# A change to a kernel

A Trainium2 kernel in raw Bass for eight cores. Each change is traced through the code before it is run; then its result is given, and at the end why.

## The inputs

From the reference program:

~~~python
D_MODEL = 1024
BATCH = 8
SEQ = 2048
DEPTH = 2
PLE_DIM = 256
HEAD_DIM = 64
DA_HEADS = 4
DA_V = 2 * HEAD_DIM
DA_QK = DA_HEADS * 2 * HEAD_DIM
DA_WIDTH = DA_HEADS * DA_V
MLA_HEADS = 8
MLA_NOPE = 64
MLA_ROPE = 32
MLA_V = 64
MLA_Q_RANK = 256
MLA_KV_RANK = 128
MLA_WIDTH = MLA_HEADS * MLA_V
SW_HEADS = 8
SW_KV_HEADS = 2
SW_GROUP = SW_HEADS // SW_KV_HEADS
SW_WINDOW = 128
SW_WIDTH = SW_HEADS * HEAD_DIM
N_BRANCHES = 3
REL_BUCKETS = 32
REL_MAX_DIST = 128
BIAS_HEADS = DA_HEADS + SW_HEADS
Q_BLOCK = 128
ROPE_THETA = 10000.0
EPS = 1e-6
NEG = -1e30
IN_SIZES = (DA_QK, DA_QK, DA_WIDTH, DA_WIDTH,
            MLA_Q_RANK, MLA_KV_RANK, MLA_ROPE, MLA_WIDTH,
            SW_HEADS * HEAD_DIM, SW_KV_HEADS * HEAD_DIM, SW_KV_HEADS * HEAD_DIM, SW_WIDTH,
            N_BRANCHES * D_MODEL)
IN_TOTAL = sum(IN_SIZES)
def setup_inputs(seed: int = 0) -> dict:
    key = jax.random.key(seed)
    ks = jax.random.split(key, 24)
    f32 = jnp.float32
    def nrm(k, shape, scale):
        return jax.random.normal(k, shape, f32) * scale
    def gain(k, shape):
        return 1.0 + 0.05 * jax.random.normal(k, shape, f32)
    start = jax.random.randint(ks[2], (BATCH, 1), 0, 4096, dtype=jnp.int32)
    positions = start + jnp.arange(SEQ, dtype=jnp.int32)[None, :]
    return {
        "x": nrm(ks[0], (BATCH, SEQ, D_MODEL), 1.0),
        "p": nrm(ks[1], (DEPTH, BATCH, SEQ, PLE_DIM), 1.0),
        "positions": positions,
        "rel_bias": nrm(ks[3], (REL_BUCKETS, BIAS_HEADS), 0.3),
        "norm_pre": gain(ks[4], (DEPTH, D_MODEL)),
        "norm_post": gain(ks[5], (DEPTH, D_MODEL)),
        "w_in": nrm(ks[6], (DEPTH, D_MODEL, IN_TOTAL), D_MODEL ** -0.5),
        "da_lambda": nrm(ks[7], (DEPTH, 4, HEAD_DIM), 0.1),
        "da_subln": gain(ks[8], (DEPTH, DA_V)),
        "mla_q_norm": gain(ks[9], (DEPTH, MLA_Q_RANK)),
        "mla_w_qb": nrm(ks[10], (DEPTH, MLA_Q_RANK, MLA_HEADS * (MLA_NOPE + MLA_ROPE)), MLA_Q_RANK ** -0.5),
        "mla_kv_norm": gain(ks[11], (DEPTH, MLA_KV_RANK)),
        "mla_w_kvb": nrm(ks[12], (DEPTH, MLA_KV_RANK, MLA_HEADS * (MLA_NOPE + MLA_V)), MLA_KV_RANK ** -0.5),
        "sw_sinks": nrm(ks[13], (DEPTH, SW_HEADS), 0.5),
        "w_br_a": nrm(ks[14], (DEPTH, DA_WIDTH, D_MODEL), DA_WIDTH ** -0.5),
        "w_br_b": nrm(ks[15], (DEPTH, MLA_WIDTH, D_MODEL), MLA_WIDTH ** -0.5),
        "w_br_c": nrm(ks[16], (DEPTH, SW_WIDTH, D_MODEL), SW_WIDTH ** -0.5),
        "w_out": nrm(ks[17], (DEPTH, D_MODEL, D_MODEL), D_MODEL ** -0.5),
        "w_ple_gate": nrm(ks[18], (DEPTH, D_MODEL, D_MODEL), D_MODEL ** -0.5),
        "w_ple_proj": nrm(ks[19], (DEPTH, PLE_DIM, D_MODEL), PLE_DIM ** -0.5),
    }
~~~

## The kernel

This version passes the check below. Parts that the changes do not touch are left out, as marked.

~~~python
import math
import numpy as np
import ml_dtypes
import concourse.bass as bass
import concourse.mybir as mybir
from concourse.ap import AP
from concourse.bass_utils import run_bass_kernel_spmd
F32 = mybir.dt.float32
BF16 = mybir.dt.bfloat16
I32 = mybir.dt.int32
U8 = mybir.dt.uint8
AF = mybir.ActivationFunctionType
ALU = mybir.AluOpType
AX = mybir.AxisListType
S_ = 2048
D_ = 1024
NT = 16
NL = 2
EPS = 1e-6
BIG = 1e30
IN_TOTAL = 7328
OFF = dict(a_q=0, a_k=512, a_v=1024, a_z=1536, b_lat=2048, b_z=2464,
           c_q=2976, c_k=3488, c_v=3616, c_z=3744, g=4256)
SCB = 96.0 ** -0.5
class Sem:
    def __init__(self, nc, name, seen):
        self.h = nc.alloc_semaphore(name)
        self.n = 0
        self.table = {}
        self.seen = seen.get(name, {})
        self.name = name
    def mark(self, *key, by=1):
        self.n += by
        self.table[key] = self.n
        return by
    def at(self, *key):
        return self.seen.get(key, 1)
def tile_of(st, s):
    return 8 + s // 2 if s % 2 == 0 else s // 2
C_HEADS = [0, 4, 1, 5, 2, 6, 3, 7]
JOBS = ([("a", hd, s) for hd in range(4) for s in range(16)]
        + [("b", hd, s) for hd in range(8) for s in range(16)]
        + [("c", hd, s) for hd in C_HEADS for s in range(4)])
NJ = len(JOBS)
NA = 64
NB = 128
def pieces(job):
    st, hd, s = job
    if st == "c":
        return [(0, 0, 1024)]
    n = (tile_of(st, s) + 1) * 128
    return [(m, c0, min(1024, n - c0)) for c0 in range(0, n, 1024) for m in range(2 if st == "a" else 1)]
def four(*k):
    return [k + (i,) for i in range(4)]
def eight(*k):
    return [k + (i,) for i in range(8)]
UNITS = {
# ... lines 58 to 72 left out
FIRST = [("aq", 0, i) for i in range(4)] + [("ak", 0, i) for i in range(4)]
def spread():
    after = {}
    heads = []
    for st, hd, s in JOBS:
        if (st, hd) not in heads:
# ... lines 79 to 100 left out
AFTER = spread()
LAG = 4
DUE = {n_ + LAG: [n_] for n_ in range(NJ)}
NSLOT = NJ + LAG + 4
RING = [(nm, hd) for hd in range(4) for nm in ("aq", "ak")] + [("cv",), ("ck",)] + [("cq", g) for g in range(4)]
NRING = 3
ZSEQ = [(nm, half) for nm in ("az", "bz", "cz") for half in range(2)]
def ring_key(u):
    return u[:-1] if u[:-1] in RING else None
def emit(seen):
    nc = bass.Bass("TRN2", target_bir_lowering=False)
    def DI(name, shape, dt):
        return nc.dram_tensor(name, list(shape), dt, kind="ExternalInput")
# ... lines 114 to 136 left out
    out_d = nc.dram_tensor("out", [S_, D_], F32, kind="ExternalOutput")
    scr_d = nc.dram_tensor("scr", [12, 383], F32, kind="Internal")
    bc_d = nc.dram_tensor("bc_scr", [128, 2 * 8 * 256], BF16, kind="Internal")
    xs_d = nc.dram_tensor("x_scr", [S_, D_], F32, kind="Internal")
    u_d = nc.dram_tensor("u_scr", [12, 128, S_], BF16, kind="Internal")
    ARENA = 212736
    arena = nc.alloc_sbuf_tensor("arena", [128, ARENA], U8)
    top = [0]
    def alloc(shape, dt, el):
        n = int(np.prod(shape))
        off = top[0]
        top[0] += (n * el + 63) // 64 * 64
        assert top[0] <= ARENA, ("SBUF overflow", top[0])
        return view(off, shape, dt, el)
    def view(off, shape, dt, el):
        n = int(np.prod(shape))
        a = arena[:, off:off + n * el].bitcast(dt)
        if len(shape) == 2:
            a = a.rearrange("p (a b) -> p a b", b=shape[1])
        elif len(shape) == 3:
            a = a.rearrange("p (a b c) -> p a b c", b=shape[1], c=shape[2])
        return a
    def f32(*shape): return alloc(shape, F32, 4)
    def b16(*shape): return alloc(shape, BF16, 2)
    def i32(*shape): return alloc(shape, I32, 4)
    def vf32(off, *shape): return view(off, shape, F32, 4)
    def vb16(off, *shape): return view(off, shape, BF16, 2)
    ps_t = nc.alloc_psum_tensor("ps", [128, 8, 512], F32)
    def PS(b, n=512): return ps_t[:, b, 0:n]
    def PSP(b): return ps_t[:, b:b + 2, :].rearrange("p a b -> p (a b)")
    def bcast_row(handle, off, n):
        return AP(handle, off, [[0, 128], [1, n]])
    sems = []
    def sem(name):
        s = Sem(nc, name, seen)
        sems.append(s)
        return s
# ... lines 174 to 189 left out
    s_wv = sem("dma_weights_v")
    s_wz = sem("dma_weights_z")
    s_wl = sem("dma_weights_latent")
    s_wu = sem("dma_weights_latent_up")
    s_S = sem("scores")
    s_T = sem("scores_in_sbuf")
    s_P = sem("probs")
    s_W = sem("probs_merged")
    s_PT = [sem("dma_probs_transposed_%d" % i) for i in range(4)]
    s_V = sem("pv_done")
    s_O = sem("o_copied")
    s_Od = sem("u_bc")
    s_pj = sem("projected")
    s_ev = sem("projection_copied")
    s_post = sem("projection_finished")
    s_pw = sem("pool_step")
    s_st = sem("latent_squares")
    s_rl = sem("latent_rstd")
    s_lT = [sem("dma_latent_transposed_%d" % i) for i in range(2)]
# ... lines 209 to 245 left out
    ident = b16(128)
# ... lines 247 to 286 left out
    SB = [f32(2048), f32(2048), f32(1024), f32(1024)]
# ... lines 288 to 293 left out
    UB = [vb16(o_v + 16384 + 4096 * p, NT, 128) for p in range(2)]
    o_y = top[0]
    PB = [b16(2048), b16(2048), b16(1024), b16(1024)]
    PT = [b16(16, 128), b16(16, 128), b16(8, 128), b16(8, 128)]
# ... lines 298 to 301 left out
    WR = [b16(8, 128) for _ in range(NRING)]
    o_tr = top[0]
    TR = [[f32(512), f32(512)], [f32(512), f32(512)]]
# ... lines 305 to 333 left out
    WG = [b16(8, 3, 128), b16(8, 3, 128)]
    WB = [b16(4, 3, 128), b16(4, 3, 128)]
# ... lines 336 to 352 left out
    G2 = PSP(4)
    P2 = PSP(6)
    def lam_init(l): return 0.8 - 0.6 * math.exp(-0.3 * l)
    def slot4(n):
        return (0, 2, 1, 3)[n % 4]
    def s_slots(n):
        if JOBS[n][0] == "a":
            return (0, 1) if n % 2 == 0 else (2, 3)
        return (slot4(n),)
    def wait_turned(h, l, n):
        if n >= 4:
            h.wait_ge(s_PT[n % 4].h, s_PT[n % 4].at(l, n - 4))
    def gate_of(st, hd):
        return (szC1 if st == "c" and hd >= 4 else szg[hd // 4]), (hd % 4) * 64
    def side_of(st, hd):
        return (hd // 2) % 2 if st == "b" else hd // 4
    def chunk_of(st, hd):
        return {"a": hd, "b": 4 + hd // 2, "c": 8 + hd // 2}[st]
    def d_col(n):
        return (n - NA) % 32 if JOBS[n][0] == "b" else (n % 8) * 4
    FILL = [[], []]
    for st_, hd_ in [("b", h_) for h_ in range(0, 8, 2)] + [("c", h_) for h_ in C_HEADS if h_ % 2 == 0]:
        FILL[side_of(st_, hd_)].append(chunk_of(st_, hd_))
    def units_before(n):
        out = []
        if n > 0:
            out += AFTER[(n - 1, len(pieces(JOBS[n - 1])) - 1)]
        if n < NJ:
            for p in range(len(pieces(JOBS[n])) - 1):
                out += AFTER[(n, p)]
        return out
    ALLU = FIRST + [u for n_ in range(NJ + 1) for u in units_before(n_)]
    UPOS = {u: i for i, u in enumerate(ALLU)}
    TMPU = [u for u in ALLU if u[0] in ("az", "bz", "cz", "lat", "kv", "bq")]
    TPOS = {u: i for i, u in enumerate(TMPU)}
    PAIR = {}
    np_ = 0
    for n_ in range(NJ):
        PAIR[n_] = 2 * (np_ % 2)
        np_ += len(pieces(JOBS[n_]))
    BAR = {}
    def stage_end(h, e, *dma):
        BAR[e] = BAR.get(e, 0) + 1
        for s in dma:
            h.wait_ge(s.h, s.n)
        h.drain().then_inc(s_bar.h, 1)
        h.wait_ge(s_bar.h, 5 * BAR[e])
    def pe_program(pe):
# ... lines 401 to 403 left out
        for hd in range(12):
# ... lines 405 to 408 left out
        for l in range(NL):
# ... lines 410 to 413 left out
            for c in range(8):
                wb = c % 2
                pe.wait_ge(s_w1[wb].h, s_w1[wb].at(l, c))
                for tb in range(4):
                    for br in range(3):
# ... lines 419 to 423 left out
                        for kc in range(4):
                            mm = pe.matmul(PS(pg + 1), WB[wb][:, kc, br, :], uT[:, br * 4 + kc, tb * 512:(tb + 1) * 512],
                                           start=kc == 0, stop=kc == 3)
                        mm.then_inc(s_g.h, s_g.mark(l, n))
                        n += 1
            stage_end(pe, "pe")
            def v_tile(t):
                if t >= 2:
                    pe.wait_ge(s_t1.h, s_t1.at(l, t - 2))
                for half in range(2):
                    for kc in range(8):
                        mm = pe.matmul(PS(2 * (t % 2) + half), y2[:, kc, t * 128:(t + 1) * 128], wout[:, kc, half * 512:(half + 1) * 512],
                                       start=kc == 0, stop=kc == 7)
                mm.then_inc(s_yo.h, s_yo.mark(l, t))
            def p_tile(t):
                if t > 0:
                    pe.wait_ge(s_tp.h, s_tp.at(l, t - 1))
                for half in range(2):
                    for kc in range(2):
                        mm = pe.matmul(PS(6 + half), pTl[:, kc, t * 128:(t + 1) * 128], wpp[:, kc, half * 512:(half + 1) * 512],
                                       start=kc == 0, stop=kc == 1)
                mm.then_inc(s_pp.h, s_pp.mark(l, t))
            pe.wait_ge(s_w2[0].h, s_w2[0].at(l))
            v_tile(0)
# ... lines 448 to 453 left out
            for t in range(NT):
# ... lines 455 to 457 left out
                for half in range(2):
                    for kc in range(8):
                        mm = pe.matmul(PS(4 + half), x1T[t % 3][:, kc, :], wpg[:, kc, half * 512:(half + 1) * 512], start=kc == 0, stop=kc == 7)
                mm.then_inc(s_pg.h, s_pg.mark(l, t))
                if t + 3 < NT:
                    v_tile(t + 3)
                if t + 1 < NT:
                    p_tile(t + 1)
            stage_end(pe, "pe")
    def pe_attention(pe, l):
        pair_free = {}
        o_free = {}
        piece_no = [0]
        def project(u):
            pos = UPOS[u]
            b = 6 + pos % 2
            kind = u[0]
            if pos >= 2:
                pe.wait_ge(s_ev.h, s_ev.at(l, ALLU[pos - 2]))
            ring = ring_key(u)
            if ring is not None and u[-1] == 0:
                slot = RING.index(ring) % NRING
                pe.wait_ge(s_wr[slot].h, s_wr[slot].at(l, ring))
            if kind in ("aq", "ak", "ck", "cq"):
                w = WR[RING.index(ring) % NRING]
                tb = u[-1]
                for kc in range(8):
                    mm = pe.matmul(PS(b), w[:, kc, :], hT[:, kc, tb * 512:(tb + 1) * 512], start=kc == 0, stop=kc == 7)
# ... lines 486 to 530 left out
            else:
                w = WR[RING.index(ring) % NRING]
                for t4 in range(4):
                    t = 4 * u[1] + t4
                    for kc in range(8):
                        mm = pe.matmul(PS(b)[:, t4 * 128:(t4 + 1) * 128], hT[:, kc, t * 128:(t + 1) * 128], w[:, kc, :],
                                       start=kc == 0, stop=kc == 7)
            mm.then_inc(s_pj.h, s_pj.mark(l, u))
        def scores(n, p):
            st, hd, s = JOBS[n]
# ... lines 541 to 543 left out
            if pair in pair_free:
                fs, fk = pair_free[pair]
                pe.wait_ge(fs.h, fs.at(*fk))
            if st == "c":
                kvh, g = hd // 4, hd % 4
                for half in range(2):
# ... lines 550 to 554 left out
                    for t2 in range(2):
# ... lines 556 to 559 left out
                        mm = pe.matmul(ps[:, t2 * 256 + lo:(t2 + 1) * 256], q, kr[0][kvh * 64:kvh * 64 + 64, k0:(i + 1) * 128],
                                       start=False, stop=True, skip_group_check=True)
                mm.then_inc(s_S.h, s_S.mark(l, n, p))
                pair_free[pair] = (s_P, (l, n))
                return
# ... lines 565 to 567 left out
            for half in range((w + 511) // 512):
# ... lines 569 to 573 left out
                if near < b:
                    if st == "a":
                        for part in range(2):
                            mm = pe.matmul(ps[:, near - a:b - a], ident, bA[:, part, hd, near - (i - 1) * 128:b - (i - 1) * 128],
                                           start=False, stop=True, skip_group_check=True)
                    else:
                        mm = pe.matmul(ps[:, near - a:b - a], ident, maskB[:, near - i * 128:b - i * 128],
                                       start=False, stop=True, skip_group_check=True)
            mm.then_inc(s_S.h, s_S.mark(l, n, p))
            pair_free[pair] = (s_T, (l, n, p))
        def product(n):
            st, hd, s = JOBS[n]
            bank = 4 + (n % 2 if st == "c" else (n // 4) % 2)
            if bank in o_free and (st == "c" or n % 4 == 0):
                fs, fk = o_free[bank]
                pe.wait_ge(fs.h, fs.at(*fk))
            pt = PT[slot4(n)]
            pe.wait_ge(s_PT[n % 4].h, s_PT[n % 4].at(l, n))
            if st == "a":
                i = tile_of(st, s)
                if hd == 0:
                    pe.wait_ge(s_ev.h, s_ev.at(l, ("av", i)))
                for j in range(i + 1):
                    mm = pe.matmul(PS(bank)[:, (n % 4) * 128:(n % 4 + 1) * 128], pt[:, j, :],
                                   v_all[hd // 2][:, j, (hd % 2) * 128:(hd % 2 + 1) * 128], start=j == 0, stop=j == i)
                o_free[bank] = (s_O, (l, n // 4))
            elif st == "b":
                i = tile_of(st, s)
                if s == 0:
                    pe.wait_ge(s_ev.h, s_ev.at(l, ("bv", hd // 2, 3)))
                for j in range(i + 1):
                    mm = pe.matmul(PS(bank)[:, (n % 4) * 64:(n % 4 + 1) * 64], pt[:, j, :],
                                   vB[hd // 2][:, j, (hd % 2) * 64:(hd % 2 + 1) * 64], start=j == 0, stop=j == i)
                o_free[bank] = (s_Od, (l, st, hd, s // 4))
            else:
                if hd == 0 and s == 0:
                    pe.wait_ge(s_cvp.h, s_cvp.at(l))
                k0 = (hd // 4) * 64
                for i4 in range(4):
                    i = 4 * s + i4
                    o = PS(bank)[:, i4 * 64:(i4 + 1) * 64]
                    pe.matmul(o, pt[:, 2 * i4, :], cvp[:, max(i - 1, 0), k0:k0 + 64], start=True, stop=False)
                    mm = pe.matmul(o, pt[:, 2 * i4 + 1, :], cv[:, i, k0:k0 + 64], start=False, stop=True)
                o_free[bank] = (s_Od, (l, st, hd, s))
            mm.then_inc(s_V.h, s_V.mark(l, n))
        for u in FIRST:
            project(u)
        for n in range(NSLOT):
            np_ = len(pieces(JOBS[n])) if n < NJ else 1
            for p in range(np_):
                if n < NJ:
                    st, hd, s = JOBS[n]
                    if p == 0 and s == 0:
                        if st == "a":
                            pe.wait_ge(s_ev.h, s_ev.at(l, ("ak", hd, 3)))
                        elif st == "b":
                            pe.wait_ge(s_qT[hd % 2].h, s_qT[hd % 2].at(l, hd))
                            pe.wait_ge(s_ev.h, s_ev.at(l, ("bk", hd, 3)))
                            if hd == 1:
                                pe.wait_ge(s_kr1.h, s_kr1.at(l))
                        else:
                            pe.wait_ge(s_ev.h, s_ev.at(l, ("cq", hd % 4, 3)))
                            if hd == 0:
                                pe.wait_ge(s_sk.h, s_sk.at(l, "set"))
                    scores(n, p)
                if p == 0:
                    for j in DUE.get(n, []):
                        product(j)
                if n < NJ:
                    for u in AFTER[(n, p)]:
                        project(u)
    def act_attention(act, l):
        def finish(u):
            kind = u[0]
            b = 6 + UPOS[u] % 2
            act.wait_ge(s_pj.h, s_pj.at(l, u))
            if u in TPOS and TPOS[u] >= 2:
                act.wait_ge(s_post.h, s_post.at(l, TMPU[TPOS[u] - 2]))
            if u in TPOS:
                ta, tb_ = TR[TPOS[u] % 2]
            if kind in ("aq", "cq"):
                ins = act.activation(out=qr[u[1] % 2][:, u[2] * 512:(u[2] + 1) * 512], in_=PS(b), func=AF.Copy, scale=-0.125)
            elif kind == "ak":
                ins = act.activation(out=kr[u[1] % 2][:, u[2] * 512:(u[2] + 1) * 512], in_=PS(b), func=AF.Copy)
            elif kind == "ck":
                ins = act.activation(out=kr[0][:, u[1] * 512:(u[1] + 1) * 512], in_=PS(b), func=AF.Copy)
            elif kind == "av":
                for pr_ in range(2):
                    ins = act.activation(out=v_all[pr_][:, u[1], :], in_=PS(b)[:, pr_ * 256:(pr_ + 1) * 256], func=AF.Copy)
            elif kind in ("az", "bz", "cz"):
                act.activation(out=ta, in_=PS(b), func=AF.Copy, scale=1.0 if kind == "az" else 0.5)
                ins = act.activation(out=tb_, in_=PS(b), func=AF.Tanh, scale=0.5)
            elif kind == "lat":
                t = u[1]
                if t > 0:
                    act.wait_ge(s_st.h, s_st.at(l, t - 1))
                act.activation(out=sqj[:, 0:256], in_=PS(b)[:, 0:256], func=AF.Square, accum_out=sql[:, t:t + 1])
                act.activation(out=sqj[:, 256:384], in_=PS(b)[:, 256:384], func=AF.Square, accum_out=sql[:, 16 + t:17 + t]
                               ).then_inc(s_st.h, s_st.mark(l, t))
                act.activation(out=krraw[:, t, :], in_=PS(b)[:, 384:416], func=AF.Copy)
                ins = act.activation(out=ta[:, 0:256], in_=PS(b)[:, 0:256], func=AF.Copy)
            elif kind == "kv":
                if u[1] == 0:
                    act.wait_ge(s_rl.h, s_rl.at(l))
                for t4 in range(4):
                    t = 4 * u[1] + t4
                    ins = act.activation(out=ta[:, t4 * 128:(t4 + 1) * 128], in_=PS(b)[:, t4 * 128:(t4 + 1) * 128], func=AF.Copy,
                                         scale=rsl[:, 16 + t:17 + t])
            elif kind == "bq":
                if u == ("bq", 0, 0):
                    act.wait_ge(s_uz.h, s_uz.at(l))
                ins = act.activation(out=ta[:, 0:384], in_=PS(b)[:, 0:384], func=AF.Copy)
            elif kind == "bk":
                if u[1] == 0 and u[2] == 0:
                    act.wait_ge(s_krT.h, s_krT.at(l))
                ins = act.activation(out=kr[u[1] % 2][0:64, u[2] * 512:(u[2] + 1) * 512], in_=PS(b)[0:64, :], func=AF.Copy)
            elif kind == "bv":
                ins = act.activation(out=vB[u[1]][:, 4 * u[2]:4 * u[2] + 4, :], in_=PS(b).rearrange("p (t a) -> p t a", a=128), func=AF.Copy)
            else:
                if u[1] == 0:
                    act.wait_ge(s_qT[1].h, s_qT[1].at(l, 7))
                for full in (cvp, cv):
                    ins = act.activation(out=full[:, 4 * u[1]:4 * u[1] + 4, :], in_=PS(b).rearrange("p (t a) -> p t a", a=128), func=AF.Copy)
            ins.then_inc(s_ev.h, s_ev.mark(l, u))
        def probs(n):
            st, hd, s = JOBS[n]
            last = len(pieces(JOBS[n])) - 1
            if st == "c":
                act.wait_ge(s_T.h, s_T.at(l, n, 0))
                wait_turned(act, l, n)
                src = PSP(PAIR[n]).rearrange("p (a b) -> p a b", b=256)
                dst = PB[slot4(n)].rearrange("p (a b) -> p a b", b=256)
                for i4 in range(4):
                    ins = act.activation(out=dst[:, i4, :], in_=src[:, i4, :], func=AF.Exp, scale=-1.0, bias=mn4[:, n % 2, i4:i4 + 1],
                                         accum_out=dB[:, d_col(n) + i4:d_col(n) + i4 + 1])
                ins.then_inc(s_P.h, s_P.mark(l, n))
                return
            N = (tile_of(st, s) + 1) * 128
            if st == "a":
                for m in range(2):
                    act.wait_ge(s_T.h, s_T.at(l, n, last - 1 + m))
                    buf = SB[s_slots(n)[m]]
                    dcol = d0[:, hd % 2, s:s + 1] if m == 0 else d1[:, n % 4:n % 4 + 1]
                    ins = act.activation(out=buf[:, 0:N], in_=buf[:, 0:N], func=AF.Exp, scale=-1.0,
                                         bias=mn[:, 4 * (n % 4) + 2 * m + (last // 2):4 * (n % 4) + 2 * m + (last // 2) + 1], accum_out=dcol)
                ins.then_inc(s_P.h, s_P.mark(l, n))
            else:
                act.wait_ge(s_T.h, s_T.at(l, n, last))
                wait_turned(act, l, n)
                act.activation(out=PB[slot4(n)][:, 0:N], in_=SB[s_slots(n)[0]][:, 0:N], func=AF.Exp, scale=-1.0,
                               bias=mn[:, 4 * (n % 4) + last:4 * (n % 4) + last + 1], accum_out=dB[:, d_col(n):d_col(n) + 1]).then_inc(s_P.h, s_P.mark(l, n))
        def o_copy(n):
            st, hd, s = JOBS[n]
# ... lines 727 to 730 left out
            if s in (3, 11) and hd > 0:
                act.wait_ge(s_nw.h, s_nw.at("rows", l, hd - 1, half))
                act.wait_ge(s_ua.h, s_ua.at(l, hd - 1, half))
            act.wait_ge(s_sq.h, s_sq.n)
            for k in range(4):
                act.activation(out=oj[:, k, :], in_=PS(bank)[:, k * 128:(k + 1) * 128], func=AF.Square, accum_out=sqA[:, s - 3 + k:s - 2 + k]
                               ).then_inc(s_sq.h, s_sq.mark(l, n, k))
            act.activation(out=Ocp[half][:, (gi % 2) * 4:(gi % 2) * 4 + 4, :], in_=PS(bank).rearrange("p (a b) -> p a b", b=128), func=AF.Copy
                           ).then_inc(s_O.h, s_O.mark(l, gi))
        act.wait_ge(s_lm.h, s_lm.at(l, "dots"))
        act.activation(out=stat[:, 38:40], in_=stat[:, 36:38], func=AF.Exp).then_inc(s_le.h, s_le.mark(l))
        for u in FIRST:
            finish(u)
        for n in range(NSLOT):
            if n <= NJ:
                for u in units_before(n):
                    finish(u)
            if n < NJ:
                probs(n)
            for j in DUE.get(n, []):
                if JOBS[j][0] == "a" and j % 4 == 3:
                    o_copy(j)
    def act_program(act):
        act.wait_ge(s_setv.h, s_setv.at("red"))
        act.activation(out=w1, in_=w2, func=AF.Sin, scale=0.5).then_inc(s_seta.h, s_seta.mark("s1"))
        act.wait_ge(s_setv.h, s_setv.at("abs"))
        act.activation(out=ang, in_=ang, func=AF.Sin, scale=-0.5, bias=halfpi[:, 0:1]).then_inc(s_seta.h, s_seta.mark("s2"))
        for t in range(NT):
            act.wait_ge(s_xl[t // 4].h, s_xl[t // 4].at("first", t // 4))
            if t > 0:
                act.wait_ge(s_sq.h, s_sq.n)
            act.activation(out=junk0, in_=xall[:, t, :], func=AF.Square, accum_out=stat[:, t:t + 1]).then_inc(s_sq.h, s_sq.mark("x", t))
        stage_end(act, "act")
        for l in range(NL):
            act_attention(act, l)
            stage_end(act, "act")
            for n in range(96):
                act.wait_ge(s_g.h, s_g.at(l, n))
                if n >= 2:
                    act.wait_ge(s_ac.h, s_ac.at(l, n - 2))
                act.activation(out=Tsb[n % 2], in_=PS(2 * (n % 4)), func=AF.Tanh, scale=0.5).then_inc(s_tg.h, s_tg.mark(l, n))
            stage_end(act, "act")
            def square(t):
                act.wait_ge(s_yo.h, s_yo.at(l, t))
                if t >= 2:
                    act.wait_ge(s_ysq.h, s_ysq.at(l, t - 2))
                    act.wait_ge(s_t1.h, s_t1.at(l, t - 2))
                act.activation(out=yj[t % 2], in_=V2[t % 2], func=AF.Square, accum_out=stat[:, t % 2:t % 2 + 1]).then_inc(s_ysq.h, s_ysq.mark(l, t))
            def cast(t):
                act.wait_ge(s_xr.h, s_xr.at(l, t))
                if t >= 2:
                    act.wait_ge(s_xt[(t - 2) % 3].h, s_xt[(t - 2) % 3].at(l, t - 2))
                act.activation(out=x1b[t % 2], in_=xt[t % 5], func=AF.Copy).then_inc(s_xb.h, s_xb.mark(l, t))
            square(0)
            square(1)
# ... lines 786 to 788 left out
            for t in range(NT):
                act.wait_ge(s_pg.h, s_pg.at(l, t))
                if t >= 2:
                    act.wait_ge(s_pf.h, s_pf.at(l, t - 2))
                act.activation(out=Tg[t % 2], in_=G2, func=AF.Tanh, scale=0.5).then_inc(s_pt.h, s_pt.mark(l, t))
                if t + 2 < NT:
                    cast(t + 2)
                if t + 3 < NT:
                    square(t + 3)
                if l + 1 < NL:
# ... lines 799 to 801 left out
                    if t >= 2:
                        act.wait_ge(s_hn.h, s_hn.at(l + 1, t - 2))
                    act.activation(out=yj[2], in_=xt[t % 5], func=AF.Square, accum_out=stat[:, 2 + t % 2:3 + t % 2]).then_inc(s_xq.h, s_xq.mark(l, t))
            stage_end(act, "act")
    def rsqrt_steps(dve, y, n, o, done, *key):
# ... lines 807 to 823 left out
    def dve_attention(dve, l):
        def minima(n):
            st, hd, s = JOBS[n]
            if st == "c":
                dve.wait_ge(s_S.h, s_S.at(l, n, 0))
                if n - NA - NB >= 2:
                    dve.wait_ge(s_P.h, s_P.at(l, n - 2))
                dve.tensor_reduce(out=mn4[:, n % 2, :], in_=PSP(PAIR[n]).rearrange("p (a b) -> p a b", b=256), axis=AX.X, op=ALU.min
                                  ).then_inc(s_T.h, s_T.mark(l, n, 0))
                return
            pair = PAIR[n]
            for p, (m, c0, w) in enumerate(pieces(JOBS[n])):
                dve.wait_ge(s_S.h, s_S.at(l, n, p))
                if c0 == 0:
                    if st == "a" and n >= 2 and m == 0:
                        dve.wait_ge(s_W.h, s_W.at(l, n - 2))
                    if st == "b":
                        if n - NA >= 4:
                            dve.wait_ge(s_P.h, s_P.at(l, n - 4))
                        else:
                            dve.wait_ge(s_W.h, s_W.at(l, 62 + n % 2))
# ... lines 845 to 853 left out
        def merge(n):
            st, hd, s = JOBS[n]
            N = (tile_of(st, s) + 1) * 128
            a, b = SB[s_slots(n)[0]], SB[s_slots(n)[1]]
            c = cc[:, n % 4:n % 4 + 1]
            rc = cc[:, 4 + n % 4:5 + n % 4]
            dve.wait_ge(s_P.h, s_P.at(l, n))
            if n >= 4:
                dve.wait_ge(s_W.h, s_W.at(l, n - 4))
# ... lines 863 to 870 left out
        def a_scale(n):
            st, hd, s = JOBS[n]
            half = s // 8
            dve.wait_ge(s_O.h, s_O.at(l, n // 4))
            dve.wait_ge(s_nw.h, s_nw.n)
            if hd > 0:
# ... lines 877 to 879 left out
            dve.wait_ge(s_nw.h, s_nw.n)
            dve.scalar_tensor_tensor(out=nv[:, 0:8], in0=sqA[:, 8 * half:8 * half + 8], scalar=1.0 / 128.0, in1=nc_[:, 0:8], op0=ALU.mult, op1=ALU.add
                                     ).then_inc(s_nw.h, s_nw.mark("rows", l, hd, half))
            rsqrt_steps(dve, rsA[:, 8 * half:8 * half + 8], 8, 0, s_ra, l, hd, half)
        def bc_scale(n):
            st, hd, s = JOBS[n]
            q4 = s // 4 if st == "b" else s
            side = side_of(st, hd)
            z, z0 = gate_of(st, hd)
            bank = 4 + (n % 2 if st == "c" else (n // 4) % 2)
            dve.wait_ge(s_V.h, s_V.at(l, n))
            if q4 == 0 and hd % 4 == 0:
                dve.wait_ge(s_post.h, s_post.at(l, (st + "z", hd // 4, 7)))
            if q4 == 0 and hd % 2 == 0:
                k = FILL[side].index(chunk_of(st, hd))
                if k > 0:
                    dve.wait_ge(s_uB[side].h, s_uB[side].at(l, FILL[side][k - 1]))
                else:
                    dve.wait_ge(s_ua.h, s_ua.at(l, 3, 1))
            dve.wait_ge(s_nw.h, s_nw.n)
            dve.wait_ge(s_Od.h, s_Od.n)
            c = d_col(n - 3 if st == "b" else n)
            dve.reciprocal(out=rdB, in_=dB[:, c:c + 4]).then_inc(s_nw.h, s_nw.mark())
            dve.wait_ge(s_nw.h, s_nw.n)
            for k in range(4):
                i = tile_of(st, s - 3 + k) if st == "b" else 4 * s + k
                ins = dve.scalar_tensor_tensor(out=UB[side][:, i, (hd % 2) * 64:(hd % 2 + 1) * 64], in0=PS(bank)[:, k * 64:(k + 1) * 64],
                                               scalar=rdB[:, k:k + 1], in1=z[:, i, z0:z0 + 64], op0=ALU.mult, op1=ALU.mult)
            ins.then_inc(s_Od.h, s_Od.mark(l, st, hd, q4))
        dve.wait_ge(s_row.h, s_row.at(l, "rows"))
        dve.scalar_tensor_tensor(out=fT[:, 0:64], in0=lamb[:, 0:64], scalar=1.0, in1=lamb[:, 64:128], op0=ALU.mult, op1=ALU.mult,
                                 accum_out=stat[:, 36:37])
        dve.scalar_tensor_tensor(out=fT[:, 64:128], in0=lamb[:, 128:192], scalar=1.0, in1=lamb[:, 192:256], op0=ALU.mult, op1=ALU.mult,
                                 accum_out=stat[:, 37:38]).then_inc(s_lm.h, s_lm.mark(l, "dots"))
        dve.tensor_scalar(out=gsub, in0=gsub, scalar1=0.5 * (1.0 - lam_init(l)), scalar2=None, op0=ALU.mult).then_inc(s_lm.h, s_lm.mark(l, "gsub"))
        dve.wait_ge(s_le.h, s_le.at(l))
# ... lines 916 to 948 left out
    def dve_program(dve):
# ... lines 950 to 957 left out
        MAGIC = 12582912.0
# ... lines 959 to 988 left out
        for hd in range(12):
# ... lines 990 to 1018 left out
            def scale(k, src, eps):
                return dve.tensor_scalar(out=nv[:, k:k + 1], in0=src, scalar1=1.0 / D_, scalar2=eps, op0=ALU.mult, op1=ALU.add)
            def post(t):
                if t >= 2:
                    dve.wait_ge(s_xr.h, s_xr.at(l, t - 2))
                dve.scalar_tensor_tensor(out=t1[t % 2], in0=V2[t % 2], scalar=stat[:, 8:9], in1=gpost, op0=ALU.mult, op1=ALU.mult
                                         ).then_inc(s_t1.h, s_t1.mark(l, t))
            def nxt(t):
                if t >= 2:
                    dve.wait_ge(s_hT[t % 2].h, s_hT[t % 2].at(l + 1, t - 2))
                dve.scalar_tensor_tensor(out=hn[t % 2], in0=xt[t % 5], scalar=stat[:, 9:10], in1=gpre, op0=ALU.mult, op1=ALU.mult
                                         ).then_inc(s_hn.h, s_hn.mark(l + 1, t))
# ... lines 1031 to 1065 left out
        def w_in(dst, c0, ncols):
            return pool.dma_start(out=dst, in_=AP(win_d, l * D_ * IN_TOTAL + c0, [[IN_TOTAL, 128], [128 * IN_TOTAL, 8], [1, ncols]]))
        def own():
            pool.wait_ge(s_post.h, s_post.n)
            pool.wait_ge(s_pw.h, s_pw.n)
            pool.wait_ge(s_ua.h, s_ua.n)
            pool.wait_ge(s_cvp.h, s_cvp.n)
# ... lines 1073 to 1087 left out
        def load_z(k):
            if k < len(ZSEQ):
                nm, half = ZSEQ[k]
                w_in(Wz, OFF[nm[0] + "_z"] + 256 * half, 256).then_inc(s_wz.h, s_wz.mark(l, ZSEQ[k], by=16))
# ... lines 1092 to 1161 left out
        def krope():
            x1, x2 = krraw[:, :, 0:16], krraw[:, :, 16:32]
            pool.wait_ge(s_ev.h, s_ev.at(l, ("lat", 15)))
            pool.wait_ge(s_post.h, s_post.n)
            pool.tensor_tensor(out=krm[0], in0=x1, in1=cosT, op=ALU.mult)
            pool.tensor_tensor(out=krm[1], in0=x2, in1=sinT, op=ALU.mult)
            pool.tensor_tensor(out=krm[2], in0=x2, in1=cosT, op=ALU.mult)
            pool.tensor_tensor(out=krm[3], in0=x1, in1=sinT, op=ALU.mult).then_inc(s_pw.h, s_pw.mark())
            pool.wait_ge(s_pw.h, s_pw.n)
            pool.wait_ge(s_kvT.h, s_kvT.at(l))
            pool.tensor_tensor(out=q_tm[:, :, 64:80], in0=krm[0], in1=krm[1], op=ALU.subtract)
            pool.tensor_tensor(out=q_tm[:, :, 80:96], in0=krm[2], in1=krm[3], op=ALU.add).then_inc(s_uz.h, s_uz.mark(l))
# ... lines 1174 to 1215 left out
            def rows(dst, handle, base, stride, nkc, c0, ncols):
                return pool.dma_start(out=dst, in_=AP(handle, base + c0, [[stride, 128], [128 * stride, nkc], [1, ncols]]))
            def load_c(c):
                wb = c % 2
                if c >= 2:
                    pool.wait_ge(s_g.h, s_g.at(l, 12 * (c - 2) + 11))
                for br in range(3):
                    pool.dma_start(out=WG[wb][:, :, br, :], in_=AP(win_d, l * D_ * IN_TOTAL + OFF["g"] + br * 1024 + c * 128,
                                                                   [[IN_TOTAL, 128], [128 * IN_TOTAL, 8], [1, 128]])
                                   ).then_inc(s_w1[wb].h, s_w1[wb].mark(l, c, by=16))
                    rows(WB[wb][:, :, br, :], wbr_d[br], l * 512 * D_, D_, 4, c * 128, 128).then_inc(s_w1[wb].h, s_w1[wb].mark(l, c, by=16))
# ... lines 1227 to 1250 left out
                pool.wait_ge(s_t1.h, s_t1.at(l, t))
                pool.wait_ge(s_xl[t % 5].h, s_xl[t % 5].at(l, t))
                pool.tensor_tensor(out=xt[t % 5], in0=xt[t % 5], in1=t1[t % 2], op=ALU.add).then_inc(s_xr.h, s_xr.mark(l, t))
            stage_end(pool, "pool")
    def sp_attention(sp, l):
        def row(out, in_):
            sp.dma_start(out=out, in_=in_).then_inc(s_row.h, s_row.mark(l, "rows", by=16))
        def turn_probs(n):
            st, hd, s = JOBS[n]
            if n >= 4:
                sp.wait_ge(s_V.h, s_V.at(l, n - 4))
            if st == "a":
                sp.wait_ge(s_W.h, s_W.at(l, n))
            else:
                sp.wait_ge(s_P.h, s_P.at(l, n))
            nb = 8 if st == "c" else tile_of(st, s) + 1
            sp.dma_start_transpose(out=PT[slot4(n)][:, 0:nb, :], in_=PB[slot4(n)][:, 0:nb * 128]).then_inc(s_PT[n % 4].h, s_PT[n % 4].mark(l, n, by=16))
        def unit_turn(u):
            if u[0] == "lat":
# ... lines 1270 to 1286 left out
        for n in range(NSLOT):
# ... lines 1288 to 1307 left out
            for j in DUE.get(n - 2, []):
                st, hd, s = JOBS[j]
                if st != "a" and hd % 2 == 1 and s == (15 if st == "b" else 3):
                    side = side_of(st, hd)
                    ch = chunk_of(st, hd)
                    k = FILL[side].index(ch)
                    sp.wait_ge(s_Od.h, s_Od.at(l, st, hd, 3))
                    if k > 0:
                        sp.wait_ge(s_ud[side].h, s_ud[side].at(l, FILL[side][k - 1]))
                    sp.dma_start_transpose(out=stg[side].rearrange("p (a b) -> p a b", b=128), in_=UB[side].rearrange("p a b -> p (a b)")
                                           ).then_inc(s_uB[side].h, s_uB[side].mark(l, ch, by=16))
            for j in DUE.get(n - 3, []):
                st, hd, s = JOBS[j]
# ... lines 1321 to 1336 left out
        def const(out, in_):
            sp.dma_start(out=out, in_=in_).then_inc(s_const.h, s_const.mark("all", by=16))
# ... lines 1339 to 1368 left out
            def load_x(t):
                if t >= 5:
                    sp.wait_ge(s_out[t % 5].h, s_out[t % 5].at(l, t - 5))
                    if l + 1 < NL:
                        sp.wait_ge(s_hn.h, s_hn.at(l + 1, t - 5))
                sp.dma_start(out=xt[t % 5], in_=src.ap()[t * 128:(t + 1) * 128, :]).then_inc(s_xl[t % 5].h, s_xl[t % 5].mark(l, t, by=16))
            def turn_x(t):
                sp.wait_ge(s_xb.h, s_xb.at(l, t))
                if t >= 3:
                    sp.wait_ge(s_pg.h, s_pg.at(l, t - 3))
                sp.dma_start_transpose(out=x1T[t % 3], in_=x1b[t % 2]).then_inc(s_xt[t % 3].h, s_xt[t % 3].mark(l, t, by=16))
            def turn_h(t):
                sp.wait_ge(s_hn.h, s_hn.at(l + 1, t))
                sp.dma_start_transpose(out=hT[:, :, t * 128:(t + 1) * 128], in_=hn[t % 2]).then_inc(s_hT[t % 2].h, s_hT[t % 2].mark(l + 1, t, by=16))
# ... lines 1383 to 1404 left out
        def _(h): pe_program(h)
        @block.scalar
        def _(h): act_program(h)
        @block.vector
        def _(h): dve_program(h)
        @block.gpsimd
        def _(h): pool_program(h)
        @block.sync
        def _(h): sp_program(h)
    return nc, {s.name: s.table for s in sems}
def build():
    return emit(emit({})[1])[0]
def _t5_bucket_np(n):
    n = np.maximum(n, 0)
    nf = np.maximum(n, 1).astype(np.float32)
    large = 16 + (np.log(nf / np.float32(16)) / np.float32(math.log(8.0)) * np.float32(16)).astype(np.int32)
    large = np.minimum(large, 31)
    return np.where(n < 16, n, large)
def host_consts():
    ident = np.eye(128, dtype=np.float32).astype(ml_dtypes.bfloat16)
    J = np.ascontiguousarray(np.eye(128, dtype=np.float32)[::-1])
# ... lines 1426 to 1436 left out
    return dict(ident=ident, J=J, oh=oh, invf=invf, mask=mask)
# ... lines 1438 to 1455 left out
_NC_CACHE = {}
def kernel(**inputs):
    if "nc" not in _NC_CACHE:
        _NC_CACHE["nc"] = build()
    nc = _NC_CACHE["nc"]
    maps = prep_inputs(inputs)
    res = run_bass_kernel_spmd(nc, maps, core_ids=list(range(8)))
    out = np.stack([np.asarray(r["out"]) for r in res.results], axis=0)
    return out.astype(np.float32)
~~~

## The check

Each version is built for the chip and then run in the instruction-level simulator with its race detector on. The run must end, and the outputs must be finite and agree with the reference within bounds. A version can fail by a data race, a semaphore race, a deadlock, NaN or inf, wrong values, a read of memory that it has not written, or a refusal by the build. The simulator fills memory that was never written with NaN and refuses most reads of bytes that still belong to an earlier tile. The race detector takes semaphore waits and drains, with what follows from them, as order. Queue order serves between TensorE's matmuls and transposes, except in the row-tile case below; on another engine it does not order a compute instruction's write after an earlier compute instruction's read, whatever the distance. It also counts as data races, when nothing orders them, two engines on one PSUM bank and 32-partition quadrant, reads included; two matmuls from different row tiles of one tiling mode into one bank and quadrant; and two Pool instructions in which different Q7 cores both read or both write the same 16 partitions, the cores being counted from each operand's start partition. A wait on an engine's compute instruction covers its earlier compute instructions. Most reads of SBUF or PSUM bytes last written under another tensor's name are refused, padding included.

## Change 1, to the kernel above

~~~diff
--- before.py
+++ after.py
@@ -196,6 +196,8 @@
     s_P = sem("probs")
     s_W = sem("probs_merged")
     s_PT = [sem("dma_probs_transposed_%d" % i) for i in range(4)]
+    s_tr = sem("probs_transposed_in_psum")
+    s_tc = sem("probs_transposed_copied")
     s_V = sem("pv_done")
     s_O = sem("o_copied")
     s_Od = sem("u_bc")
@@ -359,9 +361,21 @@
         if JOBS[n][0] == "a":
             return (0, 1) if n % 2 == 0 else (2, 3)
         return (slot4(n),)
+    def by_pe(n):
+        return JOBS[n][0] != "a" and n % 2 == 1
     def wait_turned(h, l, n):
-        if n >= 4:
+        if n >= 4 and by_pe(n - 4):
+            h.wait_ge(s_tr.h, s_tr.at(l, n - 4))
+        elif n >= 4:
             h.wait_ge(s_PT[n % 4].h, s_PT[n % 4].at(l, n - 4))
+    def o_place(n):
+        st = JOBS[n][0]
+        if st == "a":
+            return 4 + (n // 4) % 2, (n % 4) * 128
+        if st == "b":
+            return 4, 256 * ((n // 4) % 2) + (n % 4) * 64
+        return 4, 256 * (n % 2)
+    TP = ps_t[:, 5, :].bitcast(BF16)
     def gate_of(st, hd):
         return (szC1 if st == "c" and hd >= 4 else szg[hd // 4]), (hd % 4) * 64
     def side_of(st, hd):
@@ -583,39 +597,56 @@
             pair_free[pair] = (s_T, (l, n, p))
         def product(n):
             st, hd, s = JOBS[n]
-            bank = 4 + (n % 2 if st == "c" else (n // 4) % 2)
-            if bank in o_free and (st == "c" or n % 4 == 0):
-                fs, fk = o_free[bank]
+            bank, o0 = o_place(n)
+            place = (bank, o0 // 256) if st != "a" else (bank, 0)
+            if place in o_free and (st == "c" or n % 4 == 0):
+                fs, fk = o_free[place]
                 pe.wait_ge(fs.h, fs.at(*fk))
             pt = PT[slot4(n)]
-            pe.wait_ge(s_PT[n % 4].h, s_PT[n % 4].at(l, n))
+            if by_pe(n):
+                pe.wait_ge(s_tc.h, s_tc.at(l, n))
+            else:
+                pe.wait_ge(s_PT[n % 4].h, s_PT[n % 4].at(l, n))
             if st == "a":
                 i = tile_of(st, s)
                 if hd == 0:
                     pe.wait_ge(s_ev.h, s_ev.at(l, ("av", i)))
                 for j in range(i + 1):
-                    mm = pe.matmul(PS(bank)[:, (n % 4) * 128:(n % 4 + 1) * 128], pt[:, j, :],
+                    mm = pe.matmul(PS(bank)[:, o0:o0 + 128], pt[:, j, :],
                                    v_all[hd // 2][:, j, (hd % 2) * 128:(hd % 2 + 1) * 128], start=j == 0, stop=j == i)
-                o_free[bank] = (s_O, (l, n // 4))
+                o_free[(bank, 0)] = (s_O, (l, n // 4))
+                o_free[(bank, 1)] = (s_O, (l, n // 4))
             elif st == "b":
                 i = tile_of(st, s)
                 if s == 0:
                     pe.wait_ge(s_ev.h, s_ev.at(l, ("bv", hd // 2, 3)))
                 for j in range(i + 1):
-                    mm = pe.matmul(PS(bank)[:, (n % 4) * 64:(n % 4 + 1) * 64], pt[:, j, :],
+                    mm = pe.matmul(PS(bank)[:, o0:o0 + 64], pt[:, j, :],
                                    vB[hd // 2][:, j, (hd % 2) * 64:(hd % 2 + 1) * 64], start=j == 0, stop=j == i)
-                o_free[bank] = (s_Od, (l, st, hd, s // 4))
+                o_free[place] = (s_Od, (l, st, hd, s // 4))
             else:
                 if hd == 0 and s == 0:
                     pe.wait_ge(s_cvp.h, s_cvp.at(l))
                 k0 = (hd // 4) * 64
                 for i4 in range(4):
                     i = 4 * s + i4
-                    o = PS(bank)[:, i4 * 64:(i4 + 1) * 64]
+                    o = PS(bank)[:, o0 + i4 * 64:o0 + (i4 + 1) * 64]
                     pe.matmul(o, pt[:, 2 * i4, :], cvp[:, max(i - 1, 0), k0:k0 + 64], start=True, stop=False)
                     mm = pe.matmul(o, pt[:, 2 * i4 + 1, :], cv[:, i, k0:k0 + 64], start=False, stop=True)
-                o_free[bank] = (s_Od, (l, st, hd, s))
+                o_free[place] = (s_Od, (l, st, hd, s))
             mm.then_inc(s_V.h, s_V.mark(l, n))
+        def turn(n):
+            st, hd, s = JOBS[n]
+            pe.wait_ge(s_P.h, s_P.at(l, n))
+            if n - 2 >= NA:
+                pe.wait_ge(s_tc.h, s_tc.at(l, n - 2))
+            else:
+                fs, fk = o_free[(5, 0)]
+                pe.wait_ge(fs.h, fs.at(*fk))
+            nb = 8 if st == "c" else tile_of(st, s) + 1
+            for j in range(nb):
+                mm = pe.transpose(TP[:, j * 128:(j + 1) * 128], PB[slot4(n)][:, j * 128:(j + 1) * 128], ident)
+            mm.then_inc(s_tr.h, s_tr.mark(l, n))
         for u in FIRST:
             project(u)
         for n in range(NSLOT):
@@ -639,6 +670,8 @@
                 if p == 0:
                     for j in DUE.get(n, []):
                         product(j)
+                    if 0 <= n - 3 < NJ and by_pe(n - 3):
+                        turn(n - 3)
                 if n < NJ:
                     for u in AFTER[(n, p)]:
                         project(u)
@@ -737,6 +770,12 @@
                                ).then_inc(s_sq.h, s_sq.mark(l, n, k))
             act.activation(out=Ocp[half][:, (gi % 2) * 4:(gi % 2) * 4 + 4, :], in_=PS(bank).rearrange("p (a b) -> p a b", b=128), func=AF.Copy
                            ).then_inc(s_O.h, s_O.mark(l, gi))
+        def turned(n):
+            st, hd, s = JOBS[n]
+            nb = 8 if st == "c" else tile_of(st, s) + 1
+            act.wait_ge(s_tr.h, s_tr.at(l, n))
+            act.activation(out=PT[slot4(n)][:, 0:nb, :].rearrange("p a b -> p (a b)"), in_=TP[:, 0:nb * 128], func=AF.Copy
+                           ).then_inc(s_tc.h, s_tc.mark(l, n))
         act.wait_ge(s_lm.h, s_lm.at(l, "dots"))
         act.activation(out=stat[:, 38:40], in_=stat[:, 36:38], func=AF.Exp).then_inc(s_le.h, s_le.mark(l))
         for u in FIRST:
@@ -745,6 +784,8 @@
             if n <= NJ:
                 for u in units_before(n):
                     finish(u)
+            if 0 <= n - 3 < NJ and by_pe(n - 3):
+                turned(n - 3)
             if n < NJ:
                 probs(n)
             for j in DUE.get(n, []):
@@ -886,7 +927,7 @@
             q4 = s // 4 if st == "b" else s
             side = side_of(st, hd)
             z, z0 = gate_of(st, hd)
-            bank = 4 + (n % 2 if st == "c" else (n // 4) % 2)
+            bank, o0 = o_place(n - 3 if st == "b" else n)
             dve.wait_ge(s_V.h, s_V.at(l, n))
             if q4 == 0 and hd % 4 == 0:
                 dve.wait_ge(s_post.h, s_post.at(l, (st + "z", hd // 4, 7)))
@@ -903,7 +944,7 @@
             dve.wait_ge(s_nw.h, s_nw.n)
             for k in range(4):
                 i = tile_of(st, s - 3 + k) if st == "b" else 4 * s + k
-                ins = dve.scalar_tensor_tensor(out=UB[side][:, i, (hd % 2) * 64:(hd % 2 + 1) * 64], in0=PS(bank)[:, k * 64:(k + 1) * 64],
+                ins = dve.scalar_tensor_tensor(out=UB[side][:, i, (hd % 2) * 64:(hd % 2 + 1) * 64], in0=PS(bank)[:, o0 + k * 64:o0 + (k + 1) * 64],
                                                scalar=rdB[:, k:k + 1], in1=z[:, i, z0:z0 + 64], op0=ALU.mult, op1=ALU.mult)
             ins.then_inc(s_Od.h, s_Od.mark(l, st, hd, q4))
         dve.wait_ge(s_row.h, s_row.at(l, "rows"))
@@ -1257,6 +1298,8 @@
             sp.dma_start(out=out, in_=in_).then_inc(s_row.h, s_row.mark(l, "rows", by=16))
         def turn_probs(n):
             st, hd, s = JOBS[n]
+            if by_pe(n):
+                return
             if n >= 4:
                 sp.wait_ge(s_V.h, s_V.at(l, n - 4))
             if st == "a":
~~~

### Trace

1. Diff in order.
 - Two new semaphores, `s_tr` and `s_tc`.
 - New `by_pe(n)`: odd jobs of stages b and c. `wait_turned` waits on `s_tr` or `s_PT` accordingly.
 - `o_place`: stage a keeps banks 4 and 5. Stages b and c now use only bank 4, in halves at columns 0 and 256.
 - `TP`: bank 5 viewed as BF16.
 - `product`: keys `o_free` by (bank, half), and waits on `s_tc` for `by_pe` jobs.
 - New PE `turn`, called at slot n+3 after the products of that slot.
 - New ACT `turned`, called at slot n+3 before `probs`.
 - `bc_scale`: reads bank 4 at offset `o0`.
 - SP `turn_probs`: returns early for `by_pe` jobs, which drops that DMA with its waits on `s_V` of n-4 and `s_P` of n.

2. Size of `TP`. Does `TP[:, j * 128:(j + 1) * 128]` leave bank 5? A bank is 2 KiB, or 1024 bf16. NA is 64 and each b head has 16 jobs, so odd n means odd s. `tile_of` then gives s // 2, at most 7, so nb is at most 8 and 8*128 = 1024. Stage c has nb = 8. The even b jobs (nb 9 to 16) stay with the DMA. The view fits.

3. Operands of the transpose. It reads bf16 `PB` and `ident` and writes bf16 into PSUM. The Trainium skill's PSUM page says transposes write the input dtype uncast, and that those of 1- or 2-byte elements never accumulate. Unit step and even runs starting on 4-byte boundaries put each element at its own address. ACT reads PSUM in any dtype and writes bf16 to SBUF. These are legal.

4. First turn, n = 65, at PE slot 68. It waits for `s_P` of 65, whose `probs` is at ACT slot 65. n-2 = 63 is below NA, so it waits on `o_free[(5, 0)]`. Stage a group 15 (n = 60 to 63) used bank 4 + 15 % 2 = 5, and `product(63)` at slot 67 left (`s_O`, (l, 15)). `product(64)` at slot 68 sets only place (4, 0). Thus bank 5 has been copied out before the transposes. Later, turn(67) waits for `s_tc` of 65, so ACT's read of bank 5 is over. In the next layer `stage_end` separates the uses. Bank 5 is guarded.

5. `PT` and `PB` reuse. Does `turned(69)` write `PT[slot4(69)]` while `product(65)` reads it? ACT waits for `s_tr` of 69; turn(69) is at PE slot 72, after `product(65)` at slot 69, and a wait on an engine's compute instruction covers its earlier compute instructions. For n = 65 itself, `product(61)` at slot 65 precedes turn(65), and it had waited on the DMA that filled the buffer. `PB[slot4(69)]` is rewritten by `probs(69)` after `s_tr` of 65. `product(65)` waits on `s_tc` of 65 before reading. Closed by those waits.

6. Is there a cycle? At slot n, ACT does `units_before(n)`, `turned(n-3)`, `probs(n)`. PE does `scores(n, 0)`, `product(n-4)`, `turn(n-3)`, then the units of (n, 0). The `finish` of a unit of (n, 0) needs its `project`, which follows turn(n-3). That turn needs `s_P` of n-3 and `s_tc` of n-5, both from earlier ACT slots. `product(n-4)` needs `s_tc` of n-4, from ACT slot n-1. `scores` needs older `s_T` or `s_P`. Every printed wait points to earlier work, so no cycle appears.

7. Semaphore counts. `s_tr` is raised only by PE and `s_tc` only by ACT, by one each, in order. The `s_PT` keys for skipped jobs are not asked for in the printed lines, since both `wait_turned` and `product` test `by_pe`.

8. Bank 4 halves. Take a b group ending at n = 67 (place (4, 0), group 16) and the next, n = 68 to 71 (group 17, place (4, 1)). `bc_scale(67)` reads `PS(bank)[:, o0 + k * 64:...]` with bank 4, o0 = 0, on DVE, once `s_V` of 67 is reached. `product(68)` writes bank 4 from column 256, on all 128 partitions. Its `o_free` wait is keyed (4, 1), which is not yet present. For later groups the key holds the group two back. Neither names the bank's other half. Is there anything else that makes `product(68)` wait for `bc_scale(67)`?

9. Waits met by PE between `product(67)` (slot 71) and `product(68)` (slot 72).
 - `s_PT[0]` of 68: the SP DMA needs `s_V` of 64 and `s_P` of 68, all before `product(67)` is needed.
 - `scores(72, 0)`: b jobs have two pieces when s is even and one when odd. The pieces run (70,0), (70,1), (71,0), (72,0), and pairs alternate, so it waits for `s_T` of (70, 1).
 - On DVE, `bc_scale(67)` cannot stand before `minima(70)`: `scores(71, 0)` precedes `product(67)` on PE and itself waits for `s_T` of (70, 0), so that order would deadlock. It is therefore after `minima(70)`, and the wait for (70, 1) does not cover it.
 - turn(68) does not exist, because 68 is even. turn(69) follows `product(68)`.
 
 Units projected after slot 71's product may wait on `s_ev`, which can lean on `s_post`; `spread` and the rest of `dve_attention` are left out, so some slots could be ordered by chance. Such a link would have to exist at every group boundary.

10. A middle b boundary, 99 to 100: `product(100)` is group 25, place (4, 1), and waits for `s_Od` of group 23, not for the scaling of group 24 in (4, 0). The pieces repeat with the same parity, so step 9 holds again. The pattern recurs down to the last boundary, 187 to 188.

11. Stage c. `product(n+1)` at slot n+5 waits for `s_Od` of n-1 by its half, and `bc_scale(n)` reads the other half of bank 4. `scores(n+5)` waits for `s_P` of n+3, which covers `bc_scale(n)` only if DVE does it before `minima(n+3)`; that order is in left-out lines. The b stage does not depend on it.

12. Is a disjoint column range enough? By the Trainium skill's PSUM page, a TensorE write and a VectorE read in one bank and 32-partition quadrant collide even at disjoint columns. Before the change, successive groups alternated between banks 4 and 5, so the wait two groups back sufficed. Here both halves share a bank and all four quadrants.

13. Weighing. Transposes, bank 5, `PT`, `PB` and semaphores close. The one fault is that PE writes one half of bank 4 while DVE may read the other, first at `product(68)` against `bc_scale(67)`, with no printed wait between them. The check counts it as a data race. The forecast is a PSUM bank conflict; the only doubt is an incidental order through the left-out unit schedule.

Verdict before the run: it fails with a data race (chance of passing: 5 in 100).

### Result

The version failed with a data race.

~~~text
PsumBankConflict: PSUM bank conflict (core 0): DVE READ(ps) and the earlier PE WRITE(ps) both use PSUM bank 4, partitions 0-31, and nothing orders them: the earlier instruction is PE instruction #2363 and engine DVE is only synchronized with PE instructions through #2357.
Prior Instruction I-2865 :  PE Matmult out=[dt.float32@ps_set+2368:[[4096, 128], [1, 64]]] in=[dt.bfloat16@arena_set+36736:[[106368, 128], [1, 64]], dt.bfloat16@arena_set+59264:[[106368, 128], [1, 128]]] start_tensor_calc=False stop_tensor_calc=True tile_size=(128, 128) tile_position=(0, 0)  update:S[pv_done]++1
Current Instruction I-23727 : DVE TensorScalarPtr out=[dt.bfloat16@arena_set+45696:[[106368, 128], [1, 64]]] in=[dt.float32@ps_set+2048:[[4096, 128], [1, 64]], dt.float32@arena_set+10608:[[53184, 128], [1, 1]], dt.bfloat16@arena_set+84608:[[106368, 128], [1, 64]]] op0=AluOpType.mult reverse0=False op1=AluOpType.mult reverse1=False apply_transpose=False is_tensor_scalar_addr=False is_scalar_tensor_tensor=True is_tensor_tensor_scan=False negate_second_output=False 
~~~

## Trying a fix

Steps 8, 12 and 13 found this fault. Column 2368 - 2048 = 320 is the PE product's second block of the upper half; DVE reads column 0. The message pairs a later product than step 13. Alternating output banks need the transposes moved into the guarded projection banks.

~~~diff
--- before.py
+++ after.py
@@ -374,7 +374,10 @@
             return 4 + (n // 4) % 2, (n % 4) * 128
         if st == "b":
-            return 4, 256 * ((n // 4) % 2) + (n % 4) * 64
-        return 4, 256 * (n % 2)
-    TP = ps_t[:, 5, :].bitcast(BF16)
+            return 4 + (n // 4) % 2, (n % 4) * 64
+        return 4 + n % 2, 0
+    def turn_pos(n):
+        return len(FIRST) + sum(len(AFTER[(k, p)]) for k in range(min(n + 3, NJ)) for p in range(len(pieces(JOBS[k]))))
+    def TP(n):
+        return ps_t[:, 6 + turn_pos(n) % 2, :].bitcast(BF16)
     def gate_of(st, hd):
         return (szC1 if st == "c" and hd >= 4 else szg[hd // 4]), (hd % 4) * 64
@@ -481,4 +484,5 @@
     def pe_attention(pe, l):
         pair_free = {}
+        turned_in = {}
         o_free = {}
         piece_no = [0]
@@ -489,4 +493,6 @@
             if pos >= 2:
                 pe.wait_ge(s_ev.h, s_ev.at(l, ALLU[pos - 2]))
+            if b in turned_in:
+                pe.wait_ge(s_tc.h, s_tc.at(l, turned_in.pop(b)))
             ring = ring_key(u)
             if ring is not None and u[-1] == 0:
@@ -641,10 +647,10 @@
             if n - 2 >= NA:
                 pe.wait_ge(s_tc.h, s_tc.at(l, n - 2))
-            else:
-                fs, fk = o_free[(5, 0)]
-                pe.wait_ge(fs.h, fs.at(*fk))
+            pos = turn_pos(n)
+            pe.wait_ge(s_ev.h, s_ev.at(l, ALLU[pos - 2]))
+            turned_in[6 + pos % 2] = n
             nb = 8 if st == "c" else tile_of(st, s) + 1
             for j in range(nb):
-                mm = pe.transpose(TP[:, j * 128:(j + 1) * 128], PB[slot4(n)][:, j * 128:(j + 1) * 128], ident)
+                mm = pe.transpose(TP(n)[:, j * 128:(j + 1) * 128], PB[slot4(n)][:, j * 128:(j + 1) * 128], ident)
             mm.then_inc(s_tr.h, s_tr.mark(l, n))
         for u in FIRST:
@@ -775,5 +781,5 @@
             nb = 8 if st == "c" else tile_of(st, s) + 1
             act.wait_ge(s_tr.h, s_tr.at(l, n))
-            act.activation(out=PT[slot4(n)][:, 0:nb, :].rearrange("p a b -> p (a b)"), in_=TP[:, 0:nb * 128], func=AF.Copy
+            act.activation(out=PT[slot4(n)][:, 0:nb, :].rearrange("p a b -> p (a b)"), in_=TP(n)[:, 0:nb * 128], func=AF.Copy
                            ).then_inc(s_tc.h, s_tc.mark(l, n))
         act.wait_ge(s_lm.h, s_lm.at(l, "dots"))
@@ -782,9 +788,12 @@
             finish(u)
         for n in range(NSLOT):
-            if n <= NJ:
-                for u in units_before(n):
-                    finish(u)
+            units = units_before(n) if n <= NJ else []
+            head = len(AFTER[(n - 1, len(pieces(JOBS[n - 1])) - 1)]) if 0 < n <= NJ else 0
+            for u in units[:head]:
+                finish(u)
             if 0 <= n - 3 < NJ and by_pe(n - 3):
                 turned(n - 3)
+            for u in units[head:]:
+                finish(u)
             if n < NJ:
                 probs(n)
~~~

Output groups alternate banks 4 and 5 again, so the two-groups-back wait suffices. Each transpose borrows the next unit's bank after s_ev of the unit two positions back; that next unit waits for s_tc. ACT copies the transposes before finishing units projected after them, which avoids a cycle. The new risks are a deadlock through the unit schedule in left-out lines and a left-out user of banks 6 and 7; both look small. Chance of passing: 84 in 100.

The patched version passed the check.

The run confirms that alternating banks 4 and 5, with the transposes in banks 6 and 7, leaves no race or deadlock; the patched version was not run on a chip. It cures the fault and keeps the odd jobs' transposes on PE. What it gives up is a bank that units do not share: a transpose waits for `s_ev`, and the next unit in its bank for `s_tc`. `o_place` mends stage c too, which no run tested alone.

## Why change 1 failed

The rule comes from the check: two engines on one PSUM bank and 32-partition quadrant need an order, whatever the columns. The Trainium skill's PSUM page settles the chip too: overlapping accesses collide even at disjoint columns, with an error and wrong data. Before the change neighbouring groups alternated between banks 4 and 5, so a wait for the group two back was enough. After it neighbouring groups share bank 4, and that same wait leaves PE's write of one half unordered with DVE's read of the other.

The trace in hindsight. The forecast was right. Step 8 found the missing wait between halves, and step 12 supplied the bank rule. One statement in step 8 is false: the key (4, 1) is already present at `product(68)`, because the stage a branch sets `o_free[(bank, 1)]`, and it holds `s_O` of group 14; that wait does not concern `bc_scale(67)`, so the conclusion stands. One detail goes beyond the evidence: step 13's "first at `product(68)` against `bc_scale(67)`". The reported write is by the second job of its group, likely 69; whether the 68 pair was ordered is not shown. The result settles the doubt in steps 9 and 13 that the left-out unit schedule might order the accesses: for the reported pair it did not. Steps 9 and 11 rested partly on left-out lines. Whether stage c raced in halves was not run; the patched version alternates its banks as well. The transposes in bank 5 were not named by the message; the patched version moves them only to free that bank for the outputs.

To carry over. When accumulators that alternated between two PSUM banks are packed into halves of one, check that each TensorE write is ordered, before or after, with the other engine's reads anywhere in the same bank and quadrant, since a wait keyed by half can leave the other half's reader unordered.
